# A change to a kernel

A Trainium2 kernel in Tile. Each change is traced through the code before it is run; then its result is given, and at the end why.

## The inputs

From the reference program:

~~~python
D_MODEL = 1024
BATCH = 1
SEQ = 512
DEPTH = 1
HEAD_DIM = 64
N_DIFF_HEADS = 4
DIFF_V_DIM = 2 * HEAD_DIM
N_SB_HEADS = 8
DIFF_QK_WIDTH = N_DIFF_HEADS * 2 * HEAD_DIM
DIFF_V_WIDTH = N_DIFF_HEADS * DIFF_V_DIM
SB_WIDTH = N_SB_HEADS * HEAD_DIM
MIX_WIDTH = DIFF_V_WIDTH + SB_WIDTH
QKV_WIDTH = 2 * DIFF_QK_WIDTH + DIFF_V_WIDTH + 3 * SB_WIDTH
QKV_SPLITS = (DIFF_QK_WIDTH, 2 * DIFF_QK_WIDTH, 2 * DIFF_QK_WIDTH + DIFF_V_WIDTH,
              2 * DIFF_QK_WIDTH + DIFF_V_WIDTH + SB_WIDTH,
              2 * DIFF_QK_WIDTH + DIFF_V_WIDTH + 2 * SB_WIDTH)
D_FF = 2816
CONV_WIDTH = 3
N_BUCKETS = 32
MAX_DISTANCE = 128
Q_BLOCK = 128
RMS_EPS = 1e-6
MIX_WIDTH_2 = D_MODEL
NSA_HEADS = MIX_WIDTH_2 // 2 // HEAD_DIM
NSA_KV_HEADS = 2
SWA_HEADS = MIX_WIDTH_2 // 2 // HEAD_DIM
SWA_KV_HEADS = 2
CMP_BLOCK = 32
CMP_STRIDE = 16
CMP_HIDDEN = 256
SEL_BLOCK = 64
SEL_TOPK = 16
SEL_Q_CHUNK = 64
NSA_WINDOW = 512
SWA_WINDOW = 128
BAND_BLOCK = 128
N_NSA_BRANCHES = 3
def setup_inputs(seed=0):
    out = dict(first_inputs(seed))
    for name, value in second_inputs(seed + 1).items():
        if name != "x":
            out[name + "_2"] = value
    return out
def setup_inputs(seed=0):
    import zlib
    import numpy as np
    out = dict(_drawn_inputs(seed))
    spreads = {}
    factors = {'lambda_q1': 3.721,
     'lambda_k1': 2.7,
     'lambda_q2': 64.0,
     'conv_b': 6.533,
     'cmp_k_pos_2': 27.021,
     'cmp_k_b1_2': 64.0,
     'cmp_v_b1_2': 21.551,
     'swa_sinks_2': 6.992}
    for name, (base, spread) in spreads.items():
        noise = np.random.default_rng([zlib.crc32(name.encode()), seed]).standard_normal(out[name].shape)
        drawn = base * np.exp(spread * noise) if base else spread * noise
        out[name] = jnp.asarray(drawn.astype(out[name].dtype))
    for name, factor in factors.items():
        out[name] = (out[name] * factor).astype(out[name].dtype)
    return out
~~~

## The kernel

This version passes the check below. Parts that the changes do not touch are left out, as marked.

~~~python
import math
from contextlib import ExitStack
import concourse.bass as bass
import concourse.tile as tile
from concourse import mybir
F32 = mybir.dt.float32
F32R = mybir.dt.float32r
AF = mybir.ActivationFunctionType
ALU = mybir.AluOpType
AX = mybir.AxisListType
PSUM = bass.MemoryType.PSUM
P = 128
T = 512
D = 1024
NT = T // P
KD = D // P
FF = 2816
KF = FF // P
EPS = 1e-6
NEG = -1e30
LAM_INIT = 0.8 - 0.6
N_BUCKETS = 32
C_CAUSAL = 0
C_DIST = P
C_BAND = C_DIST + 512
C_CMP = C_BAND + 256
C_CMASK = C_CMP + 4 * 32
C_SLOPE = C_CMASK + 32
C_END = C_SLOPE + 8
E_COLS = 640
def f32(ap):
    return ap.bitcast(F32)
def bcast_rows(ap, n):
    return bass.AP(tensor=ap.tensor, offset=ap.offset, ap=[[0, P], [1, n]])
class Core:
    def __init__(self, tc, stack):
        self.tc, self.nc = tc, tc.nc
        pool = lambda name, bufs=1, **kw: stack.enter_context(tc.tile_pool(name=name, bufs=bufs, **kw))
        self.const = pool("const")
        self.wp = pool("weights")
        self.HT = pool("hidden").tile([P, 2, 2, KD, 256], F32R, name="HT")
        self.np = pool("norm")
# ... lines 43 to 48 left out
    def share(self, **uses):
        self.uses = {u: list(b) for u, b in uses.items()}
    def turn(self, use):
        i = self.uses[use].pop(0)
        self.uses[use].append(i)
        return i
    def bank(self, use, shape=None, dtype=F32):
        if isinstance(use, str):
            i = self.turn(use)
        else:
            i, use = use, "n"
        return self.ps.tile(shape or [P, 512], dtype, tag=f"bank{i}", bufs=1, name="ps_" + use)
    def fetch(self, src, r0, nk, cols):
        n = sum(c[1] for c in cols)
        st = self.wp.tile([P, nk, n], F32, tag="stage", bufs=2, name="stage")
        v = src.rearrange("(k p) n -> p k n", p=P)
        at = 0
        for c0, m in cols:
            self.nc.sync.dma_start(st[:, :, at:at + m], v[:, r0:r0 + nk, c0:c0 + m])
            at += m
        return st
    def split(self, src, ft=None, lo_on=None):
        shape = list(src.shape)
        if ft:
            hi, lo = (ft.tile(shape, F32R, tag="ft", bufs=self.nft, name=x) for x in ("xhi", "xlo"))
        else:
            hi = self.wp.tile(shape, F32R, tag="whi", bufs=3, name="whi")
            lo = self.wp.tile(shape, F32R, tag="wlo", bufs=3, name="wlo")
        self.nc.scalar.copy(hi, src)
        (lo_on or self.lo_on).tensor_sub(lo, src, f32(hi))
        return hi, lo
    def halves(self, src, n, pool):
        hi = pool.tile([P, 512], F32R, tag="hl", bufs=self.nhl, name="th")
        lo = pool.tile([P, 512], F32R, tag="hl", bufs=self.nhl, name="tl")
        self.nc.scalar.copy(hi[:, :n], src)
        self.nc.vector.tensor_sub(lo[:, :n], src, f32(hi[:, :n]))
        return hi, lo
    def mm3(self, out, a, b, first, last, **kw):
        mm = self.nc.tensor.matmul
        mm(out, a[0], b[0], start=first, stop=False, **kw)
        mm(out, a[0], b[1], start=False, stop=False, **kw)
        mm(out, a[1], b[0], start=False, stop=last, **kw)
    def align(self):
        self.np.tile([P, 8], F32, name="fill")
    def small(self, shape, name):
        return self.np.tile(shape, F32, tag="small" + name, bufs=3, name=name)
    def rstd(self, ss, n, width, times=None):
        nc = self.nc
        ms = self.small([P, n], f"ms{n}")
        if times is None:
            nc.vector.tensor_scalar(ms, ss, 1.0 / width, EPS, op0=ALU.mult, op1=ALU.add)
        else:
            nc.vector.scalar_tensor_tensor(ms, times, EPS, times, op0=ALU.mult, op1=ALU.mult)
            nc.vector.scalar_tensor_tensor(ms, ss, 1.0 / width, ms, op0=ALU.mult, op1=ALU.add)
        r = self.small([P, n], f"rs{n}")
        nc.gpsimd.tensor_tensor(r, ms, self.minus_half[:, :n], op=ALU.pow)
        return r
    def behind(self, *marks):
        stack = ExitStack()
        for m in marks:
            if m in self.marks:
                stack.enter_context(self.tc.issue_after(self.marks[m]))
        return stack
    def row_rstd(self, src, junk, mark=None):
        nc = self.nc
        s2 = self.small([P, 2], "s2")
        for u in range(2):
            i = nc.scalar.activation(junk[u], src[u], AF.Square, scale=D ** -0.5, accum_out=s2[:, u:u + 1])
        self.marks[mark] = i.ins
        ms = self.small([P, 1], "ms")
        nc.vector.scalar_tensor_tensor(ms, s2[:, 0:1], s2[:, 1:2], self.eps, op0=ALU.add, op1=ALU.add)
        r = self.small([P, 1], "r")
        nc.gpsimd.tensor_tensor(r, ms, self.minus_half[:, :1], op=ALU.pow)
        return r
    def norm_rows(self, src, gain, then=None, mark=None):
        nc = self.nc
        h = self.np.tile([P, D], F32, tag="rows", bufs=4, name="rows")
        r = self.row_rstd([src[:, 0:512], src[:, 512:]], [h[:, 0:512], h[:, 512:]], f"{mark}x")
        for u in range(2):
            c = slice(u * 512, (u + 1) * 512)
            g = gain[u] if isinstance(gain, list) else gain[:, c]
            self.marks[f"{mark}r"] = nc.vector.scalar_tensor_tensor(h[:, c], src[:, c], r, g, op0=ALU.mult, op1=ALU.mult).ins
            if then:
                then(u, h)
        return h
    def norm_to_hidden(self, src, gain, t, banks=("t", "t")):
        nc = self.nc
        def then(u, h):
            q = self.bank(banks[u], [P, 4, P])
            for k in range(4):
                nc.tensor.transpose(q[:, k, :], h[:, (u * 4 + k) * P:(u * 4 + k + 1) * P], self.ident)
            hi, lo = (self.HT[:, t // 2, i, u * 4:u * 4 + 4, t % 2 * P:t % 2 * P + P] for i in range(2))
            self.marks[f"{t}h"] = nc.scalar.copy(hi, q).ins
            self.marks[f"{t}l"] = nc.vector.tensor_sub(lo, q, f32(hi)).ins
        self.norm_rows(src, gain, then, t)
    def hidden(self, part, k, c):
        if c.stop - c.start > 256:
            return self.HT[:, :, part, k, :]
        return self.HT[:, c.start // 256, part, k, c.start % 256:(c.stop - 1) % 256 + 1]
    def gain(self, ap):
        g = self.np.tile([P, D], F32, tag="gain", bufs=2, name="gain")
        self.nc.sync.dma_start(g, bcast_rows(ap, D))
        return g
    def post_norm_add(self, banks, gain, x, r, t):
        nc = self.nc
        y = [self.np.tile([P, 512], F32, tag="half", bufs=2, name="y") for _ in range(2)]
        for u in range(2):
            c = slice(u * 512, (u + 1) * 512)
            nc.vector.scalar_tensor_tensor(y[u], banks[u], r, gain[:, c], op0=ALU.mult, op1=ALU.mult)
            e = nc.vector if u else nc.gpsimd
            self.marks[f"{t}a"] = e.tensor_add(x[:, c], x[:, c], y[u]).ins
    def columns(self, w, tag="mm"):
        q = self.bank(tag)
        self.columns_of(q, w, slice(0, T), True)
        return q
    def columns_of(self, q, w, c, first):
        out = q.rearrange("p (a b) -> p a b", a=2) if c.stop - c.start > 256 else q[:, c]
        for k in range(KD):
            self.mm3(out, (w[0][:, k, :], w[1][:, k, :]), [self.hidden(i, k, c) for i in range(2)],
                     first and k == 0, k == KD - 1, skip_group_check=True)
    def parts(self, src, nk, c0, order, spare=None):
        for k0 in order:
            n = min(4, nk - k0)
            st = self.fetch(src, k0, n, [(c0, 512)])
            for j in range(0, n, 2):
                last = k0 == order[-1] and j + 2 == n
                yield k0 + j, self.split(st[:, j:j + 2, :], spare if last else None)
    def rows(self, banks, aT, parts, tiles, first, last, by_tile=1):
        steps = []
        for k, w in parts:
# ... lines 179 to 187 left out
            steps = []
    def out_rows(self, aT, src, nk, finish, first=None, order=None, spare=None):
        first = first or self.uses["t"] + self.uses["o"]
        rest = [i for i in range(8) if i not in first]
# ... lines 192 to 200 left out
        for _ in range((nk + 1) // 2 - keep if keep else 0):
            self.rows(b, aT, [next(parts)], range(NT), 0, nk - 1)
        self.share(t=first[2:], mm=(rest[0], first[0]), s=(rest[1], first[1]), o=rest[2:])
        load, begin, finish, hold = finish
        for tiles in ((0, 1), (2, 3)):
# ... lines 206 to 215 left out
    def head_norm(self, o, nsub, width, gcol, out, pool, times=None, banks=("t", "t")):
# ... lines 217 to 220 left out
        sq = pool.tile([P, NT * nsub, width], F32, tag="hn", bufs=3, name="sq")
# ... lines 222 to 226 left out
        nat = pool.tile([P, NT * nsub, width], F32, tag="hn", bufs=3, name="nat")
# ... lines 228 to 235 left out
def make_consts(cx, I):
    nc = cx.nc
    cp = cx.const
    cx.ident = cp.tile([P, P], F32, name="ident")
    nc.sync.dma_start(cx.ident, I["identity"])
    cx.c = cp.tile([P, C_END], F32, name="c")
    cx.dist = cx.c[:, C_DIST:C_DIST + 512]
    cx.band = cx.c[:, C_BAND:C_BAND + 256]
    mh = cp.tile([P, 8], F32, name="mh")
    nc.vector.memset(mh, -0.5)
    cx.minus_half = mh
    cx.eps = cp.tile([P, 1], F32, name="eps")
    nc.vector.memset(cx.eps, EPS)
    cx.junk = cp.tile([P, 512], mybir.dt.bfloat16, name="junk")
    cx.minus_one = cp.tile([P, 1], F32, name="m1")
    nc.vector.memset(cx.minus_one, -1.0)
def diff_tables(cx, I, pool):
    nc = cx.nc
    m = pool.tile([P, 4, P], F32, tag="e", bufs=cx.ne, name="m")
    nc.sync.dma_start(m, I["squares"])
    r = pool.tile([P, 4, P], F32R, name="squares_r")
    nc.vector.tensor_copy(r[:, 0], cx.ident)
    nc.vector.tensor_copy(r[:, 1:], m[:, 1:])
    cx.ident_r, cx.strict_r, cx.cum_r, cx.one_r = (r[:, i] for i in range(4))
    flip = pool.tile([P, P], F32R, name="flip")
    nc.vector.tensor_copy(flip, m[:, 0])
    tab = pool.tile([N_BUCKETS, 4], F32, name="tab")
    nc.sync.dma_start(tab, I["rel_bias"])
    tabs = pool.tile([N_BUCKETS, 2, 4], F32R, name="tabs")
    nc.vector.tensor_copy(tabs[:, 0], tab)
    nc.vector.tensor_sub(tabs[:, 1], tab, f32(tabs[:, 0]))
    e = cx.np.tile([N_BUCKETS, E_COLS], F32, tag="rows", bufs=4, name="e")
    nc.sync.dma_start(e, I["buckets"])
    er = cx.np.tile([N_BUCKETS, E_COLS], F32R, tag="rows", bufs=4, name="er")
    nc.vector.tensor_copy(er, e)
    vec = cx.np.tile([8, E_COLS], F32, tag="rows", bufs=4, name="vec")
# ... lines 272 to 275 left out
    scratch = cx.dram.tile([8, E_COLS], F32, name="scratch")
    nc.sync.dma_start(scratch, vec)
    def band(h):
        b = pool.tile([P, 512], F32, tag="band", bufs=2, name="band")
        q = cx.bank("o")
        for x in range(2):
            rev = cx.np.tile([P, 512], F32R, tag="half", bufs=2, name="rev")
            v = scratch[4 * x + h:4 * x + h + 1, :]
            nc.gpsimd.dma_start(rev, bass.AP(tensor=v.tensor, offset=v.offset, ap=[[1, P], [1, 512]]))
            nc.tensor.matmul(q, flip, rev, start=x == 0, stop=x == 1)
        nc.vector.tensor_copy(b[:, :384], q[:, :384])
        nc.vector.tensor_add(b[:, 384:], q[:, 384:], cx.c[:, C_CAUSAL:C_CAUSAL + P])
        return b
    lv = cx.np.tile([P, 4, 64], F32, tag="rows", bufs=4, name="lv")
    for i, n in enumerate(("lambda_q1", "lambda_k1", "lambda_q2", "lambda_k2")):
        nc.sync.dma_start(lv[:, i, :], bcast_rows(I[n], 64))
    nc.vector.tensor_mul(lv[:, 0:4:2, :], lv[:, 0:4:2, :], lv[:, 1:4:2, :])
    ls = pool.tile([P, 16], F32, name="ls")
    nc.vector.tensor_reduce(ls[:, 0:2], lv[:, 0:4:2, :], axis=AX.X, op=ALU.add)
    nc.scalar.activation(ls[:, 0:2], ls[:, 0:2], AF.Exp)
    nc.vector.tensor_sub(ls[:, 2:3], ls[:, 0:1], ls[:, 1:2])
    nc.vector.tensor_scalar(ls[:, 2:3], ls[:, 2:3], LAM_INIT, -1.0, op0=ALU.add, op1=ALU.mult)
    return band, ls[:, 2:3]
def stack_q(cx, q, r, pool, scale, t=None):
    nc = cx.nc
    a, b = slice(64 * r, 64 * r + 64), slice(64 - 64 * r, 128 - 64 * r)
    if t is None:
        t = pool.tile([P, T], F32R, tag="q", bufs=cx.nq, name="qs")
    nc.scalar.activation(t[a], q[a], AF.Copy, scale=scale)
    nc.vector.scalar_tensor_tensor(t[b], q[a], scale, f32(t[a]), op0=ALU.mult, op1=ALU.subtract)
    return t
def stack_k(cx, q, r, pool):
    nc = cx.nc
    a, b = slice(64 * r, 64 * r + 64), slice(64 - 64 * r, 128 - 64 * r)
    u = pool.tile([P, T], F32R, tag="k", bufs=cx.nk, name="ka")
    v = pool.tile([P, T], F32R, tag="k", bufs=cx.nk, name="kb")
    nc.scalar.copy(u[a], q[a])
    nc.vector.tensor_sub(u[b], q[a], f32(u[a]))
    nc.gpsimd.dma_start(v[0:64], u[64:128])
    nc.gpsimd.dma_start(v[64:128], u[0:64])
    return u, v
def sb_head(cx, Q, K, v, h, pool):
# ... lines 318 to 320 left out
    at = cx.turn("z")
# ... lines 322 to 325 left out
    for u, (tag, blocks) in enumerate(units):
# ... lines 327 to 336 left out
        e = pool.tile([P, 512], F32, tag="e", bufs=cx.ne, name="e")
        nc.scalar.activation(e[:, :n], q[:, :n], AF.Abs)
        nc.scalar.activation(e[:, :n], e[:, :n], AF.Exp, scale=-1.0)
        nc.scalar.activation(e[:, :n], e[:, :n], AF.Ln, bias=1.0)
        nc.vector.scalar_tensor_tensor(e[:, :n], q[:, :n], 0.0, e[:, :n], op0=ALU.max, op1=ALU.add)
        hi = pool.tile([P, 512], F32R, tag="hl", bufs=cx.nhl, name="sph")
        lo = pool.tile([P, 512], F32R, tag="hl", bufs=cx.nhl, name="spl")
        nc.vector.tensor_copy(hi[:, :n], e[:, :n])
        (nc.gpsimd if u in SB_SP else nc.vector).tensor_sub(lo[:, :n], e[:, :n], f32(hi[:, :n]))
        z.append((q, n))
        sp.append((hi, lo))
    for u, (q, n) in enumerate(z):
        for s in sp[u]:
# ... lines 350 to 362 left out
    for u, (tag, blocks) in enumerate(units):
        q, n = z[u]
        a = pool.tile([P, 512], F32, tag="e", bufs=cx.ne, name="a")
# ... lines 366 to 368 left out
        hi = pool.tile([P, 512], F32R, tag="hl", bufs=cx.nhl, name="ah")
        lo = pool.tile([P, 512], F32R, tag="hl", bufs=cx.nhl, name="al")
        nc.vector.tensor_copy(hi[:, :n], a[:, :n])
        (nc.gpsimd if u in SB_A else nc.vector).tensor_sub(lo[:, :n], a[:, :n], f32(hi[:, :n]))
        for j, q0, nq, c in blocks:
            vj = v[j // 2][:, j % 2, h]
# ... lines 375 to 378 left out
def row_pair(cx, i0, pool, name):
    if i0 and cx.wide_rows:
        t = rows_tile(cx, name, F32)
        return pair_views([t[:, 0], t[:, 1]], i0)
    tiles = [pool.tile([P, cx.e_cols], F32, tag="e", bufs=cx.ne, name=name) for _ in range(1 if i0 == 0 else 2)]
    return pair_views(tiles, i0)
def pair_views(x, i0):
    if i0 == 0:
        return x[0][:, 0:P], x[0][:, P:3 * P]
    return [y[:, :(i0 + i + 1) * P] for i, y in enumerate(x)]
def neg_logits(cx, p, q, bias, scale, low):
    cx.nc.vector.tensor_tensor_reduce(out=p, in0=q, in1=bias, scale=-scale, scalar=3e38,
                                      op0=ALU.add, op1=ALU.min, accum_out=low)
def logits(cx, Q, K, i0):
    q = pair_views([cx.bank("s") for _ in range(1 if i0 == 0 else 2)], i0)
    for i in range(2):
        t = i0 + i
        for s, kk in enumerate(K):
            cx.nc.tensor.matmul(q[i], Q[:, t * P:(t + 1) * P], kk[:, 0:(t + 1) * P], start=t != 1 and s == 0, stop=s == 1,
                                skip_group_check=True)
    return q
def diff_head(cx, Q, K, v, h, band, lam, pool):
# ... lines 401 to 404 left out
    st = pool.tile([P, 2, 2, NT], F32, tag="dst", bufs=3, name="dst")
    for i0 in (0, 2):
        e = []
        for m in range(2):
            e.append(row_pair(cx, i0, pool, "p"))
            for i, x, q in zip((i0, i0 + 1), e[m], logits(cx, Q[m], K[m], i0)):
                low, tot = st[:, m, 0, i:i + 1], st[:, m, 1, i:i + 1]
                neg_logits(cx, x, q, band[:, 512 - (i + 1) * P:], 1.0, low)
                nc.scalar.activation(x, x, AF.Exp, scale=-1.0, bias=low, accum_out=tot)
        c = pool.tile([P, 2], F32, tag="dc", bufs=4, name="dc")
        nc.vector.reciprocal(c, st[:, 1, 1, i0:i0 + 2])
        nc.vector.scalar_tensor_tensor(c, c, lam, st[:, 0, 1, i0:i0 + 2], op0=ALU.mult, op1=ALU.mult)
        for i, x, y in zip((0, 1), *e):
            if i0 + i in DIFF_POOL:
                nc.gpsimd.tensor_tensor(y, y, c[:, i:i + 1].to_broadcast([P, (i0 + i + 1) * P]), op=ALU.mult)
                nc.gpsimd.tensor_add(x, x, y)
            else:
                nc.vector.scalar_tensor_tensor(x, y, c[:, i:i + 1], x, op0=ALU.mult, op1=ALU.add)
        for j0, hi, lo in transposed_pair(cx, e[0], i0 + 1, pool):
            for j in range(j0, min(j0 + 2, i0 + 2)):
                n = P if j == i0 + 1 else 256
                cc = slice((j - j0) * 256, (j - j0) * 256 + n)
                for vv, aa in ((0, hi), (1, hi), (0, lo)):
                    mm(o[:, (i0 + 2) * P - n:(i0 + 2) * P], v[vv][:, j, h * P:(h + 1) * P], aa[:, cc],
# ... lines 429 to 431 left out
def transposed_pair(cx, p, i, pool):
    for j0 in range(0, i + 1, 2):
        q = cx.bank("t")
        n = 0
        for j in (j0, j0 + 1):
            for r in range(1 if j == i else 0, 2):
                cx.nc.tensor.transpose(q[:, n:n + P], p[r][:, j * P:(j + 1) * P], cx.ident)
                n += P
        yield (j0,) + cx.halves(q[:, :n], n, pool)
def natural(cx, src, c0, out):
    nc = cx.nc
    st = cx.fetch(src, 0, KD, [(c0, 256)])
    banks = [cx.bank("mm", [P, 2, 256]) for _ in range(2)]
    for k0 in range(0, KD, 4):
        w = cx.split(st[:, k0:k0 + 4, :])
        for kk in range(4):
            for t in range(NT):
                k, c = k0 + kk, slice(t * P, (t + 1) * P)
                cx.mm3(banks[t // 2][:, t % 2, :], [cx.hidden(i, k, c) for i in range(2)],
                       (w[0][:, kk, :], w[1][:, kk, :]), k == 0 and t % 2 == 0, k == KD - 1,
                       skip_group_check=True)
    for t in range(NT):
        q = banks[t // 2][:, t % 2, :].rearrange("p (h d) -> p h d", h=4)
        nc.scalar.copy(out[0][t], q)
        nc.vector.tensor_sub(out[1][t], q, f32(out[0][t]))
LAST = 3
ADD_HOLD = ('1h',)
KEEP = 2
KEEP8 = 0
KEEP_O = 2
ADD = 1
DIFF_POOL = (1, 3)
SB_SP = ()
SB_A = ()
WIDE = True
NSA_REC = ()
NSA_POOL = (0, 1, 2)
WIN_POOL = (0, 1, 2, 3)
MIX_BUFS = (8, 12, 6, 8)
ATT_BUFS = (6, 11, 6, 9)
PLAN_1 = [{'mm': (0, 1), 's': (2, 3), 't': (4, 5), 'o': (6, 7), 'n': (0,)}, '+p', 'start', '+v', 'tables', 'v0', {'mm': (0, 1), 'z': (2, 3, 4, 5, 6, 7), 'o': (6, 7), 'n': (3, 6)}, 'S0', 'S1', 'S2', 'S3', 'v1', 's2', 'ns0', 'b1', '+p', 'S4', 's3', 'S5', 'ns1', 'S6', 'S7', 'd0', 'ns2', 'b0', 'd1', 'ns3', 'd2', 'w0', {'mm': (0,), 's': (2, 3), 't': (4, 5, 1), 'o': (6, 7), 'n': (0,)}, '+v', 'w1', {'mm': (0, 1), 's': (2, 3, 4), 't': (5, 6), 'o': (7,), 'n': (0,)}, 'b2', 'D0', 'd3', {'mm': (0, 1), 's': (2, 3), 't': (4, 5), 'o': (6, 7), 'n': (0,)}, 'nd0', 'D1', {'mm': (0, 1), 's': (2, 3), 't': (4, 5), 'o': (6, 7), 'n': (0,)}, 'nd1', 'D2', 'nd2', 'b3', 'D3', '+p', {'n': (3,)}, 'nd3']
OWN_1 = (4, 5, 6, 7)
FIRST_1 = ((1, 6, 7, 2), (4, 0))
def attention_1(cx, I, first, finish):
    nc, tc = cx.nc, cx.tc
    w = I["w_qkv"][0]
    with tc.tile_pool(name="att1", bufs=1, reuse_waits="tile") as pool:
        cx.nq, cx.nk, cx.ne, cx.nhl = ATT_BUFS
        cx.e_cols = 512
        cx.wide_rows = False
        gd = pool.tile([P, 1], F32, name="gd")
        nc.sync.dma_start(gd, I["diff_subln"].rearrange("o d -> d o"))
        nc.vector.tensor_scalar(gd, gd, 1.0 - LAM_INIT, None, op0=ALU.mult)
        gs = pool.tile([P, 1], F32, name="gs")
        for r in range(2):
            nc.sync.dma_start(gs[64 * r:64 * r + 64], I["sb_norm"].rearrange("o d -> d o"))
        own = [tuple(pool.tile([P, T], F32R, tag="mix", bufs=8, name="mix") for _ in range(2)) for _ in range(4)]
        view = mix_view(cx)
# ... lines 490 to 493 left out
        def stacks(n, q, k):
            for out, st, bank in ((Q, lambda b, r: stack_q(cx, b, r, pool, 0.125), q), (K, lambda b, r: stack_k(cx, b, r, pool), k)):
                if bank is not None:
                    out.setdefault(n, []).extend(st(bank, r) for r in range(2))
        def start():
            first.append(cx.fetch(w, 0, KD, [(1536 + P, P)]))
            ww = [cx.split(st, lo_on=e) for st, e in zip(first, (nc.gpsimd, nc.gpsimd, None))]
            banks = [cx.bank(i) for i in ("mm", "s", "mm")]
            for c in (slice(0, 256), slice(256, T)):
                for q, wi in zip(banks, ww):
                    cx.columns_of(q, wi, c, c.start == 0)
            stacks("s0", banks[0], None)
            stacks("s0", None, banks[1])
            stacks("s1", banks[2], None)
            stacks("s1", None, cx.columns(cx.split(cx.fetch(w, 0, KD, [(2048 + P, P)]))))
        def project(n):
            c0, c1 = (1536, 2048) if n[0] == "s" else (0, 512)
            c = int(n[1]) * P
            st = cx.fetch(w, 0, KD, [(c0 + c, P), (c1 + c, P)])
            stacks(n, cx.columns(cx.split(st[:, :, :P])), None)
            stacks(n, None, cx.columns(cx.split(st[:, :, P:])))
        def value(n):
            where, tag, bufs = {"v": (cx.np, "rows", 4), "w0": (pool, "v", 2), "w1": (cx.np, "gain", 2)}[n if n[0] == "w" else "v"]
            if n[0] == "v":
                v[n] = [where.tile([P, 2, 4, 2, 64], F32R, tag=tag, bufs=bufs, name="v") for _ in range(2)]
                out = [[v[n][t // 2][:, t % 2, :, i] for t in range(NT)] for i in range(2)]
            else:
                v[n] = [where.tile([P, NT, 256], F32R, tag=tag, bufs=bufs, name="v") for _ in range(2)]
                out = [[x[:, t].rearrange("p (h d) -> p h d", h=4) for t in range(NT)] for x in v[n]]
            natural(cx, w, (2560 if n[0] == "v" else 1024) + 256 * int(n[1]), out)
        def sb(h):
            p, r = h // 2, h % 2
            if r == 0:
                o[f"s{p}"] = pool.tile([P, T], F32, tag="hn", bufs=3, name="ot")
            b = sb_head(cx, Q[f"s{p}"][r], K[f"s{p}"][r], v[f"v{h // 4}"], h % 4, pool)
            c = slice(64 * r, 64 * r + 64)
            if ADD == 0:
                nc.vector.tensor_add(o[f"s{p}"][c], b[:64], b[64:])
            else:
                nc.scalar.copy(o[f"s{p}"][c], b[64 - 64 * r:128 - 64 * r])
                nc.vector.tensor_add(o[f"s{p}"][c], o[f"s{p}"][c], b[c])
        def diff(h):
            o[f"d{h}"] = pool.tile([P, T], F32, tag="hn", bufs=3, name="ot")
            b, z[f"d{h}"] = diff_head(cx, Q[f"d{h}"], K[f"d{h}"], v[f"w{h // 2}"], h % 2, z[f"b{h}"], z["lam"], pool)
            nc.scalar.copy(o[f"d{h}"], b)
        def norm(n):
            h = int(n[1])
            banks = (cx.turn("n"), cx.turn("n"))
            if n[0] == "s":
                cx.head_norm(o[n], 2, 64, gs, mix[4 + h], pool, banks=banks)
            else:
                cx.head_norm(o[n], 1, P, gd, mix[h], pool, z[n], banks)
        for x in PLAN_1:
            if isinstance(x, dict):
                cx.share(**x)
            elif x[0] == "+":
                cx.lo_on = nc.gpsimd if x[1] == "p" else nc.vector
            elif x == "start":
                start()
# ... lines 553 to 566 left out
        cx.lo_on = nc.vector
        cx.out_rows(lambda i, k, c: mix[k][i][:, c], I["w_o"][0], KD, finish(), *FIRST_1)
def mix_view(cx):
    v = cx.HT[:, 1].rearrange("p i k c -> p (i k c)").rearrange("p (k i c) -> p k i c", k=4, i=2)
    return [(v[:, k, 0, :], v[:, k, 1, :]) for k in range(4)]
def ffn(cx, w_in, w_out, pool, pair, finish):
    nc = cx.nc
    gT = (pool.tile([P, KF, T], F32R, tag="gh", name="gh"), pool.tile([P, KF, T], F32R, tag="gl", name="gl"))
    for f0 in range(0, KF, 2):
        st = [cx.fetch(w_in, 0, KD, [(c + f0 * P, 256)] if f0 else [(c, P), (c + P, P)]) for c in (0, FF)]
        runs = [((0, 1), slice(0, 256)), ((0, 1), slice(256, T))] if f0 == 0 else [((u,), slice(0, T)) for u in range(2)]
        w, banks = {}, {}
        for us, c in runs:
            for u in us:
                if u not in w:
                    w[u] = []
                    for i, x in enumerate(st):
                        with cx.behind(*(("1h", "1l") if f0 == 0 and u + i else ())):
                            w[u].append(cx.split(x[:, :, u * P:(u + 1) * P],
                                                 *((pool, nc.gpsimd) if f0 + u == 1 and i else ())))
                    banks[u] = [cx.bank(tag) for tag in ("mm", "s")]
                for q, ww in zip(banks[u], w[u]):
                    cx.columns_of(q, ww, c, c.start == 0)
                if c.stop < T:
                    continue
                f = f0 + u
                g = pair(f, *banks[u])
                nc.scalar.copy(gT[0][:, f, :], g)
                nc.vector.tensor_sub(gT[1][:, f, :], g, f32(gT[0][:, f, :]))
    cx.out_rows(lambda i, k, c: gT[i][:, k, c], w_out, KF, finish, spare=pool)
def conv_pair(cx, I, pool):
    nc = cx.nc
    nf = 2 * KF
    nat = pool.tile([nf, 4, P], F32, tag="ft", bufs=cx.nft, name="cnat")
    nc.sync.dma_start(nat[:, 0:3, :], I["conv_w"][0].rearrange("c (f p) -> f c p", p=P))
    nc.sync.dma_start(nat[:, 3, :], I["conv_b"][0].rearrange("(f p) -> f p", p=P))
    q = cx.bank("t", [P, 4, P])
    for i in range(4):
        nc.tensor.transpose(q[:, i, :nf], nat[:, i, :], cx.ident[:nf, :nf])
    col = pool.tile([P, 4, nf], F32, name="ccol")
    nc.vector.tensor_copy(col, q[:, :, :nf])
    def conv(u, f, a):
        nc.scalar.activation(a, u, AF.Identity, scale=col[:, 2, f:f + 1], bias=col[:, 3, f:f + 1])
        for s in (1, 2):
            nc.vector.scalar_tensor_tensor(a[:, s:], u[:, :T - s], col[:, 2 - s, f:f + 1], a[:, s:],
                                           op0=ALU.mult, op1=ALU.add)
        return a
    def pair(f, gate, up):
        t = pool.tile([P, 2, T], F32, tag="ft", bufs=cx.nft, name="conv")
        a, b = conv(gate, f, t[:, 0]), conv(up, KF + f, t[:, 1])
        nc.scalar.activation(a, a, AF.Gelu_apprx_tanh)
        nc.vector.tensor_mul(a, a, b)
        return a
    return pair
def silu_pair(cx, pool):
    nc = cx.nc
    def pair(f, gate, up):
        a = pool.tile([P, 2, T], F32, tag="ft", bufs=cx.nft, name="silu")[:, 0]
        nc.scalar.activation(a, gate, AF.Silu)
        nc.vector.tensor_mul(a, a, up)
        return a
    return pair
def second_layers(cx, I, pool):
    st = cx.np.tile([P, 512], F32, tag="half", bufs=2, name="w2")
    v = st[:, :256].rearrange("p (n k d) -> p n k d", n=2, k=2)
    for n, which in enumerate("kv"):
        cx.nc.sync.dma_start(v[:, n], I[f"cmp_{which}_w2_2"][0].rearrange("(k p) d -> p k d", p=P))
    hi, lo = (pool.tile([P, 2, 2, 64], F32R, name="w2" + x) for x in "hl")
    cx.nc.scalar.activation(hi, v, AF.Copy, scale=0.5)
    cx.nc.vector.scalar_tensor_tensor(lo, v, 0.5, f32(hi), op0=ALU.mult, op1=ALU.subtract)
    return [(hi[:, n], lo[:, n]) for n in range(2)]
def positions(cx, I, pool):
    nc = cx.nc
    q = cx.bank("mm")
    pos = pool.tile([P, 2, 16], F32, name="pos")
    for n, which in enumerate("kv"):
        nat = cx.np.tile([P, 512], F32, tag="half", bufs=2, name="cpos")[:16, :P]
        nc.sync.dma_start(nat, I[f"cmp_{which}_pos_2"][0].rearrange("(m i) d -> m (i d)", i=2))
        nc.tensor.transpose(q[:, n * 16:n * 16 + 16], nat, cx.ident[:16, :16])
    nc.vector.tensor_copy(pos.rearrange("p n m -> p (n m)"), q[:, :32])
    return pos
def rows_tile(cx, name, dt):
    return cx.np.tile([P, 2, 512], dt, tag="rows", bufs=4, name=name)
def pairs(cx, bank):
    Z = rows_tile(cx, "Z", F32)
    for g in range(2):
        src = bank[64 * g:64 * g + 64]
        cx.nc.scalar.copy(Z[0:64, g, :], src)
        cx.nc.vector.tensor_copy(Z[64:128, g, 0:T - 1], src[:, 1:])
    return Z
def blocks(cx, Z, pos):
    nc = cx.nc
    zp = rows_tile(cx, "zp", F32)
    out = [cx.np.tile([P, 8, 2, 64], F32R, tag=tag, bufs=bufs, name="zs") for tag, bufs in (("rows", 4), ("gain", 2))]
    nc.gpsimd.memset(zp, 0.0)
    for s in range(2):
        zv = zp[:, s].rearrange("p (m g c) -> p m g c", m=8, g=2)
# ... lines 664 to 671 left out
def compress(cx, I, which, z, w2, pool, kc):
    nc = cx.nc
    H = cx.bank("o")
# ... lines 675 to 687 left out
    b1 = cx.np.tile([P, 512], F32, tag="half", bufs=2, name="b1")[:64, :256]
    b = I[f"cmp_{which}_b1_2"]
    nc.sync.dma_start(b1, bass.AP(tensor=b.tensor, offset=b.offset, ap=[[0, 64], [1, 256]]))
    hs = cx.np.tile([P, 512], F32, tag="half", bufs=2, name="hs")[:64, :256]
    nc.vector.tensor_add(hs, H[:64, :256], b1)
    nc.vector.tensor_add(hs, hs, H[64:, :256])
    u = b1
    nc.scalar.activation(u, hs, AF.Square)
    nc.vector.tensor_scalar(u, u, 0.044715, 1.0, op0=ALU.mult, op1=ALU.add)
    nc.vector.tensor_mul(u, u, hs)
    nc.scalar.activation(u, u, AF.Tanh, scale=(2.0 / math.pi) ** 0.5)
    nc.vector.scalar_tensor_tensor(hs, u, 1.0, hs, op0=ALU.add, op1=ALU.mult)
    q, o = H[:, 256:384], H[:, 384:512]
    for u in range(2):
        nc.tensor.transpose(q[:, u * 64:(u + 1) * 64], hs[:, u * P:(u + 1) * P], cx.ident[:64, :64])
    n = 1 if which == "k" else 4
    hh, hl = (cx.np.tile([P, 512], F32R, tag="half", bufs=2, name=x)[:, :128 * n]
# ... lines 705 to 726 left out
def cmp_attention(cx, Q, g, KC, gate, pool):
    nc = cx.nc
    mm = nc.tensor.matmul
    PT = cx.np.tile([P, 2, T], F32R, tag="gain", bufs=2, name="pct")
    hs = slice(4 * g, 4 * g + 4)
    shape = [P, 2, 4, 32]
    slope = cx.c[:, None, C_SLOPE + 4 * g:C_SLOPE + 4 * g + 4, None].to_broadcast(shape)
    dist = cx.c[:, C_CMP:C_CMP + 128].rearrange("p (i c) -> p i c", i=NT)
    for i0 in range(0, NT, 2):
        q = cx.bank("s", [P, 2, 4, 64])
# ... lines 737 to 741 left out
        p = pool.tile([P, cx.e_cols], F32, tag="e", bufs=cx.ne, name="pc")[:, :256]
# ... lines 743 to 745 left out
        m = pool.tile([P, 8], F32, tag="cm", bufs=4, name="cm")
        nc.vector.tensor_reduce(m, p3, axis=AX.X, op=ALU.max)
        nc.vector.tensor_sub(p3, p3, m[:, :, None].to_broadcast([P, 8, 32]))
        nc.gpsimd.tensor_mul(p4, p4, slope)
        nc.scalar.activation(p, p, AF.Exp)
        s = pool.tile([P, 8], F32, tag="cm", bufs=4, name="cs")
        nc.vector.tensor_reduce(s, p3, axis=AX.X, op=ALU.add)
        nc.vector.reciprocal(s, s)
        s4 = s.rearrange("p (i r) -> p i r", i=2)
        nc.vector.tensor_mul(s4, s4, gate[:, i0:i0 + 2, hs, 0])
        if i0 == 0:
            nc.vector.tensor_mul(p4[:, 0], p4[:, 0], cx.c[:, None, C_CMASK:C_CMASK + 32].to_broadcast([P, 4, 32]))
        nc.gpsimd.tensor_mul(p3, p3, s[:, :, None].to_broadcast([P, 8, 32]))
        b = cx.bank("t", [P, 2, P])
        for i in range(2):
            nc.tensor.transpose(b[:, i, :], p[:, i * P:(i + 1) * P], cx.ident)
        c = slice(i0 * P, (i0 + 2) * P)
        bf = b.rearrange("p i q -> p (i q)")
        nc.scalar.copy(PT[:, 0, c], bf)
        nc.vector.tensor_sub(PT[:, 1, c], bf, f32(PT[:, 0, c]))
    return PT
PLAN = ['R', 'V', 'bk', 'ek', 'Q0', 'bv', 'S', 'ev', 'B', 'W2', 'W0', {'mm': (1,), 's': (2, 3), 't': (4, 5, 0), 'o': (6, 7)}, 'T', 'Q4', 'C0', 'W4', '+p', 'N2', {'mm': (1,), 's': (2, 3), 't': (4, 5, 0), 'o': (6, 7)}, 'N0', 'W6', {'s': (2, 3), 't': (4, 5, 0, 1), 'o': (6, 7)}, '+v', 'C1', 'N4', {'s': (2, 3), 't': (4, 5, 0, 1), 'o': (6, 7)}, 'N6']
FIRST = ((1, 6, 7, 2), (4, 0))
def exec_step(x, L, cx, QB):
# ... lines 770 to 772 left out
    if x[0] == "+":
        cx.lo_on = cx.nc.gpsimd if x[1] == "p" else cx.nc.vector
        return
    n, a = x[0], x[1:]
# ... lines 777 to 784 left out
    elif n == 'R': L['raw']()
    elif n == 'b': L['begin'](a)
    elif n == 'e': L['end'](a)
    else: raise ValueError(x)
def mixer(cx, I, finish):
# ... lines 790 to 792 left out
    with tc.tile_pool(name="mixer", bufs=1, reuse_waits="tile") as pool:
        cx.nq, cx.nk, cx.ne, cx.nhl = MIX_BUFS
        cx.e_cols = 528
        cx.wide_rows = WIDE
        sink = pool.tile([P, 8], F32, name="sink")
        nc.sync.dma_start(sink, bcast_rows(I["swa_sinks_2"], 8))
        nsink = pool.tile([P, 8], F32, name="nsink")
        nc.vector.tensor_scalar(nsink, sink, -1.0, None, op0=ALU.mult)
        KC = pool.tile([P, 2, 2, 32], F32R, name="KC")
        VC = pool.tile([P, 2, 2, 64], F32R, name="VC")
        def proj(c0):
            st = cx.fetch(w, 0, KD, [(c0, 256)])
            for u in range(2):
                yield cx.columns(cx.split(st[:, :, u * P:(u + 1) * P]))
        def keys(c0):
            st = cx.fetch(w, 0, KD, [(c0, 128)])
            q = cx.columns(cx.split(st))
            return [stack_k(cx, q, g, pool) for g in range(2)]
        def queries(c0, n0, rows=False):
            Q = []
            for q in proj(c0):
                t = rows_tile(cx, "qs", F32R) if rows else None
                Q += [stack_q(cx, q, r, pool, scale(n0 + len(Q) + r), t[:, r] if rows else None) for r in range(2)]
            return Q
        scale = lambda h: 0.125 * 2.0 ** (h + 1)
        st = cx.fetch(w, 0, KD, [(1816, 128)]), cx.fetch(w, 0, KD, [(1304, 256)])
        ww = [cx.split(st[0])] + [cx.split(st[1][:, :, u * P:(u + 1) * P]) for u in range(2)]
        banks = [cx.bank(i) for i in ("mm", "s", "mm")]
        for c in (slice(0, 256), slice(256, T)):
            for q, wi in zip(banks, ww):
                cx.columns_of(q, wi, c, c.start == 0)
        KB = [stack_k(cx, banks[0], g, pool) for g in range(2)]
        QB = [stack_q(cx, banks[1 + h // 2], h % 2, pool, scale(h)) for h in range(4)]
        cx.share(mm=(0, 1), s=(2, 3), t=(4, 5), o=(6, 7))
        V = pool.tile([P, NT, 6, 2, 64], F32R, name="V")
        gate = pool.tile([P, NT, 8, 3], F32, name="gate")
        def values():
# ... lines 830 to 832 left out
            for k0 in range(0, KD, 4):
                st = cx.fetch(w, k0, 4, cols)
                for j in (0, 2):
                    ww = cx.split(st[:, j:j + 2, :])
                    for kk in range(2):
                        k = k0 + j + kk
                        for t in range(NT):
                            c = slice(t * P, (t + 1) * P)
                            cx.mm3(banks[t][:, :nv], [cx.hidden(i, k, c) for i in range(2)],
                                   (ww[0][:, kk, :], ww[1][:, kk, :]), k == 0, k == KD - 1)
            for t in range(NT):
                for o, n, c in ((0, 4, 0), (4, 2, 280)):
                    src = banks[t][:, c:c + 64 * n].rearrange("p (b d) -> p b d", b=n)
                    nc.scalar.copy(V[:, t, o:o + n, 0], src)
                    nc.vector.tensor_sub(V[:, t, o:o + n, 1], src, f32(V[:, t, o:o + n, 0]))
                nc.scalar.activation(gate[:, t].rearrange("p h b -> p (h b)"), banks[t][:, 256:280], AF.Exp, scale=-1.0)
            nc.vector.tensor_scalar(gate, gate, 1.0, None, op0=ALU.add)
            nc.vector.reciprocal(gate, gate)
        own = [tuple(pool.tile([P, T], F32R, tag="mix", bufs=8, name="mix") for _ in range(2)) for _ in range(4)]
        view = mix_view(cx)
        mix = own[:2] + view[:2] + own[2:] + view[2:]
        def put(o, s, r):
            c = slice(64 * r, 64 * r + 64)
            nc.scalar.copy(s[c], o[64 - 64 * r:128 - 64 * r])
            nc.vector.tensor_add(s[c], s[c], o[c])
        def put_pair(s, dst):
            nc.scalar.copy(dst[0], s)
            nc.gpsimd.tensor_sub(dst[1], s, f32(dst[0]))
        def pv(o, v, p, first=False):
            mm(o, v.rearrange("k x d -> k (x d)"), p[0], start=first, stop=False, skip_group_check=True)
            mm(o[:64], v[:, 0], p[1], start=False, stop=False, skip_group_check=True)
        def window(h):
# ... lines 865 to 867 left out
            stat = pool.tile([P, 2, 2, NT], F32, tag="stat", bufs=4, name="stat")
            for i in range(NT):
# ... lines 870 to 877 left out
                p = pool.tile([P, cx.e_cols], F32, tag="e", bufs=cx.ne, name="pw")[:, :514].rearrange("p (r c) -> p r c", r=2)
                nc.gpsimd.tensor_copy(p[:, :, n], nsink[:, h:h + 2])
                for r in range(2):
                    nc.vector.tensor_tensor_reduce(
                        out=p[:, r, :n], in0=q[:, r, :n], in1=cx.band[:, 256 - n:], scale=-2.0 ** -(h + r + 1),
                        scalar=nsink[:, h + r:h + r + 1], op0=ALU.add, op1=ALU.min, accum_out=low[:, r:r + 1])
                for r in range(2):
                    nc.scalar.activation(p[:, r, :n + 1], p[:, r, :n + 1], AF.Exp, scale=-1.0, bias=low[:, r:r + 1],
                                         accum_out=tot[:, r:r + 1])
                nc.vector.reciprocal(tot, tot)
                if i in WIN_POOL:
                    nc.gpsimd.tensor_tensor(p[:, :, :n], p[:, :, :n], tot[:, :, None].to_broadcast([P, 2, n]), op=ALU.mult)
                else:
                    for r in range(2):
                        nc.vector.tensor_scalar(p[:, r, :n], p[:, r, :n], tot[:, r:r + 1], None, op0=ALU.mult)
                ps += [p[:, :, j * P:(j + 1) * P] for j in range(nb)]
                if i % 2 == 0:
# ... lines 895 to 904 left out
            s = cx.np.tile([P, 512], F32, tag="half", bufs=2, name="s")
# ... lines 906 to 908 left out
        def nsa_pair(h):
            s = cx.np.tile([P, 512], F32, tag="half", bufs=2, name="s")
            for r in range(2):
                nsa(h + r, s)
            put_pair(s, mix[h // 2])
        def nsa(h, s):
            g, r, slope = h // 4, h % 4, 2.0 ** -(h + 1)
            o = cx.bank("o")
            c = slice(32 * r, 32 * r + 32)
            for b, name in enumerate(("slc", "win")):
                stat = pool.tile([P, 2, 4], F32, tag="stat", bufs=4, name="stat")
                for i0 in (0, 2):
                    low, tot = stat[:, 0, i0:i0 + 2], stat[:, 1, i0:i0 + 2]
                    ps = row_pair(cx, i0, pool, "p")
                    for i, p, q in zip((i0, i0 + 1), ps, logits(cx, Q[h], K[name][g], i0)):
                        n = (i + 1) * P
                        neg_logits(cx, p, q, cx.dist[:, 512 - n:], slope, low[:, i - i0:i - i0 + 1])
                        nc.scalar.activation(p, p, AF.Exp, scale=-1.0, bias=low[:, i - i0:i - i0 + 1],
                                             accum_out=tot[:, i - i0:i - i0 + 1])
                    if i0 // 2 in NSA_REC:
                        nc.vector.reciprocal(tot, tot)
                    else:
                        nc.gpsimd.tensor_tensor(tot, tot, cx.minus_one.to_broadcast([P, 2]), op=ALU.pow)
                    nc.gpsimd.tensor_tensor(tot, tot, gate[:, i0:i0 + 2, h, b + 1], op=ALU.mult)
                    for i, p in zip((i0, i0 + 1), ps):
                        t = tot[:, i - i0:i - i0 + 1]
                        if i in NSA_POOL:
                            nc.gpsimd.tensor_tensor(p, p, t.to_broadcast([P, (i + 1) * P]), op=ALU.mult)
                        else:
                            nc.vector.tensor_scalar(p, p, t, None, op0=ALU.mult)
                    for j0, hi, lo in transposed_pair(cx, ps, i0 + 1, pool):
                        for j in range(j0, min(j0 + 2, i0 + 2)):
                            n = P if j == i0 + 1 else 256
                            cc = slice((j - j0) * 256, (j - j0) * 256 + n)
                            pv(o[:, (i0 + 2) * P - n:(i0 + 2) * P], V[:, j, 2 * b + g], (hi[:, cc], lo[:, cc]), b + i0 + j == 0)
            pv(o, VC[c, g], [PT[g][c, x, :] for x in range(2)])
            put(o, s, h % 2)
        K, Q, PT, z, mlp = {}, {}, {}, {}, {}
        def load_queries(h, rows=False):
            for i, q in enumerate(queries(64 * h, h, rows)):
                Q[h + i] = q
        def raw():
            z["pos"], z["w2"] = positions(cx, I, pool), second_layers(cx, I, pool)
            z["k"], z["v"] = (pairs(cx, q) for q in proj(512))
        def begin(n):
            i = "kv".index(n)
            mlp[n] = compress(cx, I, n, blocks(cx, z[n], z["pos"][:, i]), z["w2"][i], pool, (KC, VC)[i])
            next(mlp[n])
        def end(n):
            for _ in mlp[n]:
                pass
        def cmp(g):
            PT[g] = cmp_attention(cx, [Q[4 * g + r] for r in range(4)], g, KC, gate, pool)
        for step in PLAN:
            exec_step(step, locals(), cx, QB)
        cx.lo_on = nc.vector
        cx.out_rows(lambda i, k, c: mix[k][i][:, c], I["w_mix_out_2"][0], KD, finish(), *FIRST)
def body(tc, I, out, upto=9):
    nc = tc.nc
    x_in = I["x"][0].rearrange("(t p) d -> t p d", p=P)
    x_out = out[0].rearrange("(t p) d -> t p d", p=P)
    with ExitStack() as stack:
        cx = Core(tc, stack)
        nc.scalar.preload_act_table_set("natural_log_exp_and_others")
        with tc.tile_pool(name="xin", bufs=1) as pool:
            xt = [pool.tile([P, D], F32, name=f"xt{t}") for t in range(NT)]
            row = cx.np.tile([P, D], F32, tag="gain", bufs=2, name="row")[0:1]
            ones = pool.tile([1, P], F32, name="ones")
            nc.vector.memset(ones, 1.0)
            for u in range(2):
                nc.sync.dma_start(xt[0][:, u * 512:(u + 1) * 512], x_in[0][:, u * 512:(u + 1) * 512])
            nc.scalar.dma_start(row, I["attn_pre_norm"])
            make_consts(cx, I)
            nc.sync.dma_start(xt[1], x_in[1])
            first = [cx.fetch(I["w_qkv"][0], 0, KD, [(c, P)]) for c in (1536, 2048)]
            for t in (2, 3):
                nc.sync.dma_start(xt[t], x_in[t])
            nc.sync.dma_start(cx.c, I["consts"])
            g = [cx.bank("o") for _ in range(2)]
            for u in range(2):
                nc.tensor.matmul(g[u], ones, row[:, u * 512:(u + 1) * 512], start=True, stop=True)
            for t in range(NT):
                cx.norm_to_hidden(xt[t], g, t)
        xd = cx.dram.tile([NT, P, D], F32, name="xd")
        def loader(src):
            def load(t):
                x = cx.np.tile([P, D], F32, tag="rows", bufs=4, name="x")
                nc.sync.dma_start(x, src[t])
                return x
            return load
        def leave(t, x, g, last, free):
            if last == 2:
                def then(u, h):
                    c = slice(u * 512, (u + 1) * 512)
                    nc.sync.dma_start(x_out[t][:, c], h[:, c])
                cx.norm_rows(x, g, then)
                return
            if not last:
                cx.norm_to_hidden(x, g, t, free)
            nc.scalar.dma_start((x_out if last else xd)[t], x)
        def post(src, g, g2, last):
            def begin(t, banks):
                return cx.row_rstd(banks, [cx.junk] * 2, f"{t}b")
            def finish(t, x, banks, free, r):
                cx.post_norm_add(banks, g, x, r, t)
                leave(t, x, g2, last, free)
            return loader(src), begin, finish, ("1l",)
        def add(scale, g, last):
            def finish(t, x, banks, free, r):
                for u in range(2):
                    c = slice(u * 512, (u + 1) * 512)
                    i = nc.vector.scalar_tensor_tensor(x[:, c], banks[u], scale, x[:, c], op0=ALU.mult, op1=ALU.add)
                cx.marks[f"{t}a"] = i.ins
                leave(t, x, g, last, free)
            return loader(xd), lambda t, banks: cx.marks.pop(f"{t}b", None), finish, ADD_HOLD
        attention_1(cx, I, first, lambda: post(x_in, cx.gain(I["attn_post_norm"]), cx.gain(I["ffn_pre_norm"]), upto == 0))
        if upto == 0:
            return
        cx.align()
        cx.nft = 3
        with tc.tile_pool(name="ffn0", bufs=1, reuse_waits="tile") as pool:
            g, g2 = cx.gain(I["ffn_post_norm"]), cx.gain(I["ffn1_norm_2"])
            ffn(cx, I["w_up"][0], I["w_down"][0], pool, conv_pair(cx, I, pool), post(xd, g, g2, upto == 1))
        if upto == 1:
            return
        with tc.tile_pool(name="ffn1", bufs=1, reuse_waits="tile") as pool:
            g = cx.gain(I["mix_norm_2"])
            ffn(cx, I["ffn1_w_in_2"][0], I["ffn1_w_out_2"][0], pool, silu_pair(cx, pool), add(0.5, g, upto == 2))
        if upto == 2:
            return
        mixer(cx, I, lambda: add(1.0, cx.gain(I["ffn2_norm_2"]), upto == 3))
        if upto == 3:
            return
        with tc.tile_pool(name="ffn2", bufs=1, reuse_waits="tile") as pool:
            g = cx.gain(I["final_norm_2"])
            ffn(cx, I["ffn2_w_in_2"][0], I["ffn2_w_out_2"][0], pool, silu_pair(cx, pool), add(0.5, g, 2))
_INS = [
    "x", "attn_pre_norm", "w_qkv", "lambda_q1", "lambda_k1", "lambda_q2", "lambda_k2", "diff_subln", "sb_norm",
    "rel_bias", "w_o", "attn_post_norm", "ffn_pre_norm", "w_up", "conv_w", "conv_b", "w_down", "ffn_post_norm",
    "ffn1_norm_2", "ffn1_w_in_2", "ffn1_w_out_2", "mix_norm_2", "w_mix_in_2", "cmp_k_pos_2", "cmp_k_w1_2",
    "cmp_k_b1_2", "cmp_k_w2_2", "cmp_v_pos_2", "cmp_v_w1_2", "cmp_v_b1_2", "cmp_v_w2_2", "swa_sinks_2",
    "w_mix_out_2", "ffn2_norm_2", "ffn2_w_in_2", "ffn2_w_out_2", "final_norm_2",
]
def shape_constants():
    import numpy as np
    p, q = np.arange(P)[:, None], np.arange(P)[None, :]
    c = np.zeros((P, C_END), np.float32)
    m = np.stack([p + q == P - 1, np.where(p >= q, NEG, 0.0), np.where(p >= q, -1.0, 0.0),
                  np.full((P, P), -1.0)], 1).astype(np.float32)
    c[:, C_CAUSAL:C_CAUSAL + P] = np.where(q > p, NEG, 0.0)
    far = -3e32
    d = p - (np.arange(512)[None, :] - 384)
    c[:, C_DIST:C_DIST + 512] = np.where(d >= 0, -d, far)
    d = p - (np.arange(256)[None, :] - 128)
    c[:, C_BAND:C_BAND + 256] = np.where((d >= 0) & (d < 128), -d, far)
    d = p[:, :, None] + P * np.arange(4)[None, :, None] - (16 * np.arange(32) + 31)[None, None, :]
    ok = (d >= 0) & (np.arange(32) < 31)[None, None, :]
    c[:, C_CMP:C_CMP + 128] = np.where(ok, -d, far).reshape(P, 128)
    c[:, C_CMASK:C_CMASK + 32] = ok[:, 0]
    c[:, C_SLOPE:] = 2.0 ** -np.arange(1, 9)
    n = 511 - np.arange(E_COLS)
    nf = np.maximum(n, 1).astype(np.float32)
    half = N_BUCKETS // 2
    large = half + (np.log(nf / np.float32(half)) / np.float32(math.log(128 / half)) * np.float32(half)).astype(np.int32)
    b = np.where(n < half, n, np.minimum(large, N_BUCKETS - 1))
    e = ((np.arange(N_BUCKETS)[:, None] == b[None, :]) & (n >= 0)[None, :]).astype(np.float32)
    return {"identity": (p == q).astype(np.float32), "consts": c, "squares": m, "buckets": e}
def kernel(**inputs):
    import numpy as np
    import concourse.bacc as bacc
    from concourse.bass_utils import run_bass_kernel_spmd
    nc = bacc.Bacc("TRN2", target_bir_lowering=False, num_devices=1)
    given = {n: np.ascontiguousarray(inputs[n]) for n in _INS}
    given.update(shape_constants())
    arrays, args = {}, {}
    for name, a in given.items():
        arrays[f"in_{name}_dram"] = a
        args[name] = nc.dram_tensor(f"in_{name}_dram", a.shape, mybir.dt.from_np(a.dtype), kind="ExternalInput").ap()
    out = nc.dram_tensor("out_0_dram", (1, T, D), F32, kind="ExternalOutput").ap()
    with tile.TileContext(nc, schedule_with_timeline_sim=True) as tc:
        body(tc, args, out)
# ... lines 1090 to 1092 left out
~~~

## The check

Each version is built for the chip and then run in the instruction-level simulator with its race detector on. The run must end, and the outputs must be finite and agree with the reference within bounds. A version can fail by a data race, a semaphore race, a deadlock, NaN or inf, wrong values, a read of memory that it has not written, or a refusal by the build. The simulator fills memory that was never written with NaN and refuses most reads of bytes that still belong to an earlier tile. Tile gives a tile its slot at its first write; tiles of one tag take their slots in the order in which the code first writes them, while other ready work may be reordered; a deadlock over slots is found when the kernel is built.

## Change 1, to the kernel above

~~~diff
--- before.py
+++ after.py
@@ -997,12 +997,6 @@
                 return x
             return load
         def leave(t, x, g, last, free):
-            if last == 2:
-                def then(u, h):
-                    c = slice(u * 512, (u + 1) * 512)
-                    nc.sync.dma_start(x_out[t][:, c], h[:, c])
-                cx.norm_rows(x, g, then)
-                return
             if not last:
                 cx.norm_to_hidden(x, g, t, free)
             nc.scalar.dma_start((x_out if last else xd)[t], x)
@@ -1021,6 +1015,32 @@
                 cx.marks[f"{t}a"] = i.ins
                 leave(t, x, g, last, free)
             return loader(xd), lambda t, banks: cx.marks.pop(f"{t}b", None), finish, ADD_HOLD
+        def last_add(g):
+            xs = f32(cx.HT[:, 0].rearrange("p i k c -> p (i k c)")).rearrange("p (t d) -> p t d", t=NT)
+            s2 = [cx.np.tile([P, 2], F32, name="ls2") for _ in range(NT)]
+            def load(t):
+                if t == 0:
+                    for i in range(NT):
+                        nc.sync.dma_start(xs[:, i], xd[i])
+                return xs[:, t]
+            def half(t, u, bank):
+                c = xs[:, t, u * 512:(u + 1) * 512]
+                nc.vector.scalar_tensor_tensor(c, bank, 0.5, c, op0=ALU.mult, op1=ALU.add)
+                nc.scalar.activation(cx.junk, c, AF.Square, scale=D ** -0.5, accum_out=s2[t][:, u:u + 1])
+                return c
+            def begin(t, banks):
+                c = half(t, 0, banks[0])
+                nc.vector.tensor_mul(c, c, g[:, :512])
+            def finish(t, x, banks, free, _):
+                c = half(t, 1, banks[1])
+                ms, r = cx.small([P, 1], "ms"), cx.small([P, 1], "r")
+                nc.vector.scalar_tensor_tensor(ms, s2[t][:, 0:1], s2[t][:, 1:2], cx.eps, op0=ALU.add, op1=ALU.add)
+                nc.gpsimd.tensor_tensor(r, ms, cx.minus_half[:, :1], op=ALU.pow)
+                nc.scalar.activation(x[:, :512], x[:, :512], AF.Copy, scale=r)
+                nc.vector.scalar_tensor_tensor(c, c, r, g[:, 512:], op0=ALU.mult, op1=ALU.mult)
+                nc.scalar.dma_start(x_out[t][:, :512], x[:, :512])
+                nc.sync.dma_start(x_out[t][:, 512:], x[:, 512:])
+            return load, begin, finish, ()
         attention_1(cx, I, first, lambda: post(x_in, cx.gain(I["attn_post_norm"]), cx.gain(I["ffn_pre_norm"]), upto == 0))
         if upto == 0:
             return
@@ -1041,7 +1061,7 @@
             return
         with tc.tile_pool(name="ffn2", bufs=1, reuse_waits="tile") as pool:
             g = cx.gain(I["final_norm_2"])
-            ffn(cx, I["ffn2_w_in_2"][0], I["ffn2_w_out_2"][0], pool, silu_pair(cx, pool), add(0.5, g, 2))
+            ffn(cx, I["ffn2_w_in_2"][0], I["ffn2_w_out_2"][0], pool, silu_pair(cx, pool), last_add(g))
 _INS = [
     "x", "attn_pre_norm", "w_qkv", "lambda_q1", "lambda_k1", "lambda_q2", "lambda_k2", "diff_subln", "sb_norm",
     "rel_bias", "w_o", "attn_post_norm", "ffn_pre_norm", "w_up", "conv_w", "conv_b", "w_down", "ffn_post_norm",
~~~

### Trace

1. The diff, in order.
 - `leave` loses its `last == 2` branch: `norm_rows` on tag `rows` and the two `x_out` DMAs.
 - `last_add(g)` is new. It holds `xs`, an F32 view of `cx.HT[:, 0]`, four `[P, 2]` tiles named `ls2` in `cx.np`, and uses of `cx.junk`, `small` tags `ms` and `r`, `g`, `xd` and `x_out`.
 - Its returned hold is `()` in place of `ADD_HOLD`, and its `begin` returns None.
 - The ffn2 call takes `last_add(g)`.

2. Shapes of `xs`. `HT` is `[P, 2, 2, KD, 256]`, so `HT[:, 0]` has 2·8·256 = 4096 elements per partition. As `(t d)` with t = 4, d is 1024. `xs[:, t]` is `[P, 1024]`, and `xs[:, t, 512:1024]` is `[P, 512]`, matching a bank and `g[:, 512:]`. The bytes are 16 KiB inside the existing tile. This closes in bounds.

3. Do the loads into `xs` destroy hidden data that is still needed? ffn2 reads `HT[:, 0]` in `columns_of`, through `hidden`, for every f from 0 to 21. `cx.out_rows(...)` is traced after that loop, and its left operand is `gT`, not `HT`. `load(0)` therefore comes after the last reader in program order, and Tile's access history gives the four DMAs a write-after-read wait on those matmuls. No later matmul reads `HT`. The clobber suspicion closes.

4. Who writes `xd` before it is read? The mixer's `add(1.0, ..., upto == 3)` has last False, so `leave` runs `nc.scalar.dma_start((x_out if last else xd)[t], x)` for t = 0..3. `xd` is a tile of `cx.dram`, so the new reads are tracked against those writes. `xd[i]` is F32 `[P, D]` and `xs[:, i]` is F32 `[P, 1024]`: no cast, so the sync queue is legal. Whether `load(0)` precedes `begin(0)` lies in out_rows' left-out lines; nothing printed contradicts it.

5. Marks. The old `begin` popped `"{t}b"`. Those marks come only from `post`, in attention_1 and ffn0. The `add` of ffn1 popped them, and the mixer's popped again, so none remains. `"{t}a"` keeps the mixer's instruction, which is earlier than anything here; an edge to it cannot make a cycle. An empty hold only removes NoSync edges, not data waits. Closes.

6. Operands. `half` runs a Vector op with one PSUM input, the bank, and one SBUF input; the output is SBUF F32. The Square reads SBUF, writes bf16 `junk` in SBUF, and accumulates to an F32 column. `tensor_tensor(r, ms, minus_half, op=ALU.pow)` on gpsimd is all SBUF. The Copy takes a `[P, 1]` scale; the Trainium skill allows per-partition scale operands. Nothing illegal appears.

7. Arithmetic. For u = 0, x + 0.5·bank is squared and summed before `tensor_mul(c, c, g[:, :512])`; the multiply overwrites what the Square read, so it is ordered behind it. Half 1 likewise. ms = s0 + s1 + eps with scale D^-0.5 squared = 1/D. Half 0 becomes x·g·r and half 1 becomes x·r·g. That is the norm of the removed branch. `finish` starts its DMAs after both writers. The values close.

8. The four statistics tiles: `s2 = [cx.np.tile([P, 2], F32, name="ls2") for _ in range(NT)]`. No `tag` and no `bufs` are given. The pool is `self.np = pool("norm")`, whose default is `bufs=1`. Here an untagged tile takes its tag from its name, and tiles of one tag share that tag's slots. All four carry one name, whether the variable or `ls2`. Untagged tiles made together elsewhere carry distinct names: `f"xt{t}"`, `"w2" + x`. So `s2[0]`..`s2[3]` share one slot.

9. Is one slot merely slow, or does it close a cycle? `s2[0]` takes the slot at its first write, the Square in `begin(0)`. Its accessors continue into `finish(0)`: the second Square writes column 1, and the `ms` instruction reads both columns. Its release waits for all of them. `s2[1]` first needs the slot at the Square in `begin(1)`.
 Trace order `begin(0), begin(1), finish(0), finish(1)`:
 - A0: Square, writes `junk`, `s2[0][:, 0:1]`; slot taken.
 - A1: Square, writes `junk`, `s2[1][:, 0:1]`; needs the release of `s2[0]`.
 - A2, in `finish(0)`: Square, writes `junk`, `s2[0][:, 1:2]`.
 Could the scheduler put A2 ahead of A1? Their columns of `xs` and their banks differ, but `cx.junk` is one persistent tile of `const`, allocated once in `make_consts`. A1 and A2 both write all 512 columns, so A2 has a write-after-write dependency on A1. A1 waits for `s2[0]`'s release, the release waits for A2, and A2 waits for A1. That is a cycle with no other way out.

10. Does `begin(1)` really come before `finish(0)`? The calls are in out_rows' left-out lines. Printed facts: the loop is `for tiles in ((0, 1), (2, 3))`, and `begin` is a function separate from `finish` whose result is handed over as `r`, which suits starting both tiles' statistics before finishing either. If instead each tile were finished before the next began, `s2[0]` would be released after `finish(0)` and the shared slot would only serialise. The printed lines do not decide this, but the split points to the first order.

11. Correction to the scope of step 9: the `junk` edge exists in `post` as well, but there `row_rstd` takes `s2` from `small` with `bufs=3` and both columns are written within `begin`. Its release never depends on a later tile's Square. The new code alone stretches one statistics tile over both calls.

12. Remaining places. `small` `ms` and `r` are allocated and consumed within one `finish`, with three slots, so they close. Space grows by one tiny slot. `xs` columns of different t are disjoint, and the output DMAs read settled columns.

13. Weighing. Data, shapes, values and operands close. The one open finding is the single `ls2` slot held from `begin(t)` to `finish(t)`, tied to the next tile by the write order on `cx.junk`. The forecast is that the build meets a slot deadlock at the second tile's Square, with the remaining doubt in the left-out call order.

Verdict before the run: it deadlocks (chance of passing: 25 in 100).

### Result

The version deadlocked.

~~~text
DeadlockException: Deadlock detected!
Tile ls2_11051 (needed by I-13204, InstActivation from kernel.py::1029) is waiting for a slot of tag 'ls2' (without tag= or offset=, a tile's tag is its name) of pool 'norm' (bufs=1); all of that tag's slots are held by ls2_11050.
If the tiles on a line above must be live at the same time, raise bufs= for their tag or give some of them another tag.
  line 1108, in kernel: with tile.TileContext(nc, schedule_with_timeline_sim=True) as tc:
~~~

## Trying a fix

Step 9 found it: `ls2_11051`, needed by Square I-13204, waits for the one slot of tag 'ls2' in pool 'norm' (bufs=1), held by `ls2_11050`. All four statistics must coexist; one tile `[P, NT, 2]` supplies that in one slot.

~~~diff
--- before.py
+++ after.py
@@ -1018,5 +1018,6 @@
         def last_add(g):
             xs = f32(cx.HT[:, 0].rearrange("p i k c -> p (i k c)")).rearrange("p (t d) -> p t d", t=NT)
-            s2 = [cx.np.tile([P, 2], F32, name="ls2") for _ in range(NT)]
+            stat = cx.np.tile([P, NT, 2], F32, name="ls2")
+            s2 = [stat[:, t] for t in range(NT)]
             def load(t):
                 if t == 0:
~~~

One tile holds eight F32 columns, 32 bytes per partition, so no statistics write waits for another tile's release, and writes of different columns need no cycle even if they are ordered. The slot should grow little or not at all after padding. The remaining risk is a fault the deadlock hid, chiefly the left-out order of `load(0)` and `begin(0)`, or values. The patch should most likely pass. Chance of passing: 85 in 100.

The patched version was refused by the build.

~~~text
DOES NOT COMPILE: [INTERNAL_ERROR] [NCC_INLA001] Unhandled exception with message: === BIR verification failed ===
Reason: Instruction output is consumed by FP32r matmult I-241 but is not rounded to FP32r
Instruction: I-13197
Opcode: TensorScalarPtr
Instruction Source: (TensorScalarPtr: I-13197)Source Kernel "kernel:"File "kernel.py",line 1029
Output index: 0
Argument AP:
Access Pattern: [[8192,128],[1,512]]
Offset: 0
Memory Location: {HT_64}@SB<0,63360>(128x32768)#Internal DebugInfo: <HT_64||[128, 2, 2, 8, 256]>
[cut]
~~~

### A second try, on top of the first

The first fault is gone: no slot deadlock shows, and another fault that it hid is refused. The message, cut at its end, says that I-13197, a TensorScalarPtr with 512 F32 outputs at offset 0 of `HT_64`, is not rounded to FP32r although matmult I-241 consumes that location. In `half`, `scalar_tensor_tensor(c, bank, 0.5, c, ...)` writes through `xs`, the `f32(cx.HT[:, 0]...)` view that the change introduced. The view changes the operand's dtype, not the tile whose matmuls read it; ordering after them does not satisfy this test. The multiply, Copy and last product write there too. A repair must supply unrounded storage for four rows. Four F32 `rows` tiles of 4 KiB fit the existing four slots, which ffn2 otherwise leaves unused. Rounding would alter values.

~~~diff
--- before.py
+++ after.py
@@ -1017,5 +1017,5 @@
             return loader(xd), lambda t, banks: cx.marks.pop(f"{t}b", None), finish, ADD_HOLD
         def last_add(g):
-            xs = f32(cx.HT[:, 0].rearrange("p i k c -> p (i k c)")).rearrange("p (t d) -> p t d", t=NT)
+            xs = [cx.np.tile([P, D], F32, tag="rows", bufs=4, name="x") for _ in range(NT)]
             stat = cx.np.tile([P, NT, 2], F32, name="ls2")
             s2 = [stat[:, t] for t in range(NT)]
@@ -1023,8 +1023,8 @@
                 if t == 0:
                     for i in range(NT):
-                        nc.sync.dma_start(xs[:, i], xd[i])
-                return xs[:, t]
+                        nc.sync.dma_start(xs[i], xd[i])
+                return xs[t]
             def half(t, u, bank):
-                c = xs[:, t, u * 512:(u + 1) * 512]
+                c = xs[t][:, u * 512:(u + 1) * 512]
                 nc.vector.scalar_tensor_tensor(c, bank, 0.5, c, op0=ALU.mult, op1=ALU.add)
                 nc.scalar.activation(cx.junk, c, AF.Square, scale=D ** -0.5, accum_out=s2[t][:, u:u + 1])
~~~

All compute writes of the final residual now go to F32 tiles that no matmul reads, so the rounding test has no object. The `rows` tag already holds F32 rows at this size, so space stays the same; exactly four tiles use four slots, and their earlier holders finish in the mixer. What remains is the likely order of `load(0)` before `begin(0)`, which rests on left-out lines, and any numerical fault not yet reached by the run. Chance of passing: 85 in 100.

The patched version passed the check.

The run confirms that neither fault stops the build now and that the values agree; it was not on a chip. The patch cures both faults and gives up keeping `xs` in `HT`. The first try's "All four statistics must coexist" is not shown: the pairs `((0, 1), (2, 3))` make two likely. That ffn2 "otherwise leaves unused" the `rows` slots also rests partly on left-out lines. Distinct names, as in `f"xt{t}"`, are another likely mend.

## Why change 1 failed

Two rules decide the case. The first is that a tile without `tag=` or `offset=` takes its name as its tag, and in pool `norm` that tag has one slot. The message states the rule. The removed ending took its statistics from `small`, with `bufs=3`, and filled them inside one `row_rstd` call, so none was held until a later tile's Square.

The second fault became visible once the deadlock was gone. The build's verifier asks that a computed result, such as that of this `scalar_tensor_tensor`, written to a memory location which an FP32r matmult consumes be rounded to FP32r. It names the location, here the whole tile `HT`, and an F32 view does not change that. Order did not help: these writes come after the last matmul that reads `HT`, and they were refused all the same. Before the change, compute writes to `HT` went through its own F32R dtype, as in `nc.scalar.copy(hi, q)`, while the last residual and its norm lay in F32 `rows` tiles that no printed matmul reads.

On a chip. The build stops while the instructions are being ordered, so no program exists and nothing reaches a chip.

The trace in hindsight. Steps 8 and 9 decided the first fault; the message confirms the tag, the pool and `bufs=1`. It does not name the edge over `cx.junk`, which is read from the code.

Step 10 rested on the left-out lines of `out_rows`. The deadlock bears out that a later tile's first Square comes before the holder is released. Step 4 also left the place of `load(0)` to those lines, and step 5's reading of the empty hold depends on them. The patched version keeps both as the change wrote them, and its values agree with the reference.

The second fault was missed. Step 3 rightly found that no later matmul reads `HT`, but asked only whether data was destroyed. Step 6 checked memories and dtypes of the operands and ended with "Nothing illegal appears", which the first try's run refutes, as it does step 13's "operands close". The missing question was which tile lies under the view, and whether FP32r matmuls read it. The order of the writes does not settle that.

To carry over. When a change makes several untagged tiles of one name in a Tile pool with `bufs=1`, and each is written in one callback and finished in a later one, count how many are live at once against the slots. Then check whether a shared scratch tile such as `cx.junk` fixes the order of their writes. When a change reuses an F32R tile through an F32 view, ask also whether FP32r matmuls read that tile anywhere: an unrounded F32 result computed into it, as by the `scalar_tensor_tensor` here, is refused, even after the last of them.
